# A change to a kernel

A Trainium2 kernel in raw Bass. Each change is traced through the code before it is run; then its result is given, and at the end why.

## The inputs

From the reference program:

~~~python
D_MODEL = 1024
BATCH = 1
SEQ = 1024
DEPTH = 2
N_MIXERS = 2
PLE_DIM = 256
ROPE_THETA = 10000.0
NORM_EPS = 1e-6
Q_BLOCK = 128
MLA_HEADS = 8
MLA_Q_RANK = 256
MLA_KV_RANK = 256
MLA_NOPE_DIM = 128
MLA_ROPE_DIM = 64
MLA_V_DIM = 128
MLA_WIDTH = MLA_HEADS * MLA_V_DIM
MLA_SPLITS = [MLA_Q_RANK, MLA_Q_RANK + MLA_KV_RANK, MLA_Q_RANK + MLA_KV_RANK + MLA_ROPE_DIM]
MLA_IN = MLA_Q_RANK + MLA_KV_RANK + MLA_ROPE_DIM + MLA_WIDTH
DSA_HEADS = 8
DSA_KV_HEADS = 2
DSA_HEAD_DIM = 128
DSA_WIDTH = DSA_HEADS * DSA_HEAD_DIM
IDX_HEADS = 8
IDX_DIM = 64
TOPK_MAX = 256
DSA_SIZES = [DSA_WIDTH, DSA_KV_HEADS * DSA_HEAD_DIM, DSA_KV_HEADS * DSA_HEAD_DIM,
             IDX_HEADS * IDX_DIM, IDX_DIM, IDX_HEADS, DSA_WIDTH]
DSA_SPLITS = [int(v) for v in np.cumsum(DSA_SIZES)[:-1]]
DSA_IN = int(sum(DSA_SIZES))
N_MLA_LAYERS = (DEPTH + 1) // 2
N_DSA_LAYERS = DEPTH // 2
kernel_name = "hybrid_mla_dsa_gated_ple"
_drawn_inputs = setup_inputs
def setup_inputs(seed: int = 0) -> dict:
    key = jax.random.key(seed)
    ks = jax.random.split(key, 20)
    def w(k, shape, fan_in):
        return jax.random.normal(k, shape, jnp.float32) * (fan_in ** -0.5)
    def gain(k, shape):
        return 1.0 + 0.02 * jax.random.normal(k, shape, jnp.float32)
    x = jax.random.normal(ks[0], (BATCH, SEQ, D_MODEL), jnp.float32)
    p = jax.random.normal(ks[1], (DEPTH, BATCH, SEQ, PLE_DIM), jnp.float32)
    offset = jax.random.randint(ks[2], (BATCH, 1), 0, 1024, dtype=jnp.int32)
    positions = jnp.arange(SEQ, dtype=jnp.int32)[None, :] + offset
    return {
        "x": x,
        "p": p,
        "positions": positions,
        "norm_in": gain(ks[3], (DEPTH, D_MODEL)),
        "mla_w_in": w(ks[4], (N_MLA_LAYERS, D_MODEL, MLA_IN), D_MODEL),
        "mla_q_norm": gain(ks[5], (N_MLA_LAYERS, MLA_Q_RANK)),
        "mla_kv_norm": gain(ks[6], (N_MLA_LAYERS, MLA_KV_RANK)),
        "mla_w_uq": w(ks[7], (N_MLA_LAYERS, MLA_Q_RANK, MLA_HEADS * (MLA_NOPE_DIM + MLA_ROPE_DIM)), MLA_Q_RANK),
        "mla_w_uk": w(ks[8], (N_MLA_LAYERS, MLA_KV_RANK, MLA_HEADS, MLA_NOPE_DIM), MLA_KV_RANK),
        "mla_w_uv": w(ks[9], (N_MLA_LAYERS, MLA_KV_RANK, MLA_HEADS, MLA_V_DIM), MLA_KV_RANK),
        "mla_w_out": w(ks[10], (N_MLA_LAYERS, MLA_WIDTH, D_MODEL), MLA_WIDTH),
        "dsa_w_in": w(ks[11], (N_DSA_LAYERS, D_MODEL, DSA_IN), D_MODEL),
        "dsa_w_out": w(ks[12], (N_DSA_LAYERS, DSA_WIDTH, D_MODEL), DSA_WIDTH),
        "ple_w_proj": w(ks[13], (DEPTH, PLE_DIM, D_MODEL), PLE_DIM),
        "ple_norm": gain(ks[14], (DEPTH, D_MODEL)),
        "ple_w_gate": w(ks[15], (DEPTH, D_MODEL, D_MODEL), D_MODEL),
        "final_norm": gain(ks[16], (D_MODEL,)),
    }
def setup_inputs(seed=0):
    import zlib
    import numpy as np
    out = dict(_drawn_inputs(seed))
    spreads = {}
    factors = {'norm_in': 8.0,
     'mla_q_norm': 8.0,
     'mla_kv_norm': 8.0,
     'ple_norm': 78.048,
     'final_norm': 23.399}
    for name, (base, spread) in spreads.items():
        noise = np.random.default_rng([zlib.crc32(name.encode()), seed]).standard_normal(out[name].shape)
        drawn = base * np.exp(spread * noise) if base else spread * noise
        out[name] = __import__('jax').numpy.asarray(drawn.astype(out[name].dtype))
    for name, factor in factors.items():
        out[name] = (out[name] * factor).astype(out[name].dtype)
    return out
~~~

## The kernel

This version passes the check below. Parts that the changes do not touch are left out, as marked.

~~~python
from contextlib import ExitStack
import numpy as np
import concourse.bass as bass
from concourse import mybir
ALU = mybir.AluOpType
ACT = mybir.ActivationFunctionType
F32 = mybir.dt.float32
F32R = mybir.dt.float32r
U32 = mybir.dt.uint32
I32 = mybir.dt.int32
AX_X = mybir.AxisListType.X
P = 128
S = 1024
D = 1024
T = S // P
KD = D // P
# ... lines 17 to 29 left out
FULL = TOPK // P
PLE = 256
# ... lines 32 to 60 left out
DMA_SEMS = (["raw_ld%d" % i for i in range(RAW_SLOTS)] + ["x_ld%d" % t for t in range(T)] +
            ["const_ld", "gain", "z_st0", "z_st1", "z_ld", "xin0", "xin1", "p_ld0", "p_ld1",
             "x2_st", "st0", "st1", "cs_st", "cs_ld", "t2_ld", "k0_ld", "lat_ld", "pe_st", "pe_ld0", "pe_ld1", "out_st"])
PLAIN_SEMS = ["a_full", "b_full", "hi", "lo", "sq", "rstd", "xn", "w", "zs", "rot_in", "rot",
# ... lines 65 to 68 left out
def plan():
    steps, now = [], {n: 0 for n in DMA_SEMS + PLAIN_SEMS}
    bank_free = {b: [] for b in range(8)}
    ring_at = {"A": 0, "B": 0}
    read_by = {}
    granules = [0]
    def add(kind, incs=None, ring=None, jobs=0, freed=None, wide=False, **kw):
        s = Step()
        s.kind, s.before = kind, dict(now)
        for n, k in (incs or {}).items():
            now[n] += k * (16 if n in DMA_SEMS else 1)
        s.after = dict(now)
        s.n = dict(kw)
        s.banks, s.free = [], []
        for j in range(jobs):
            if wide:
                first = (ring_at[ring] + 1) // 2 * 2 % 4
                ring_at[ring] = first + 2
                first += 4 if ring == "B" else 0
                banks = [first, first + 1]
            else:
                banks = [ring_at[ring] % 4 + (4 if ring == "B" else 0)]
                ring_at[ring] += 1
            need = {}
            for b in banks:
                for n, v in bank_free[b]:
                    need[n] = max(need.get(n, 0), v)
            s.banks.append(banks[0])
            s.free.append(sorted(need.items()))
            for b in banks:
                bank_free[b] = [(n, s.before[n] + j + 1) for n in freed]
        steps.append(s)
        return s
    def w(chunk, d):
        lay, i, name, src, c0, n, buf = chunk
# ... lines 104 to 129 left out
    def small_w(kind, res, pieces=2, **kw):
        return [small_piece(kind, res, k, **kw) for k in range(pieces)]
    lo_at = {}
# ... lines 133 to 140 left out
    def split4(src, slot, ready, cols=CW, **kw):
        return add("split4", {"b_full": 1, "hi": 1, "lo": 1}, ring="B", jobs=1, freed=["lo"],
                   src=src, slot=slot, ready=ready, cols=cols, **kw)
# ... lines 144 to 155 left out
        read_by[RES[c[6]]] = ("a_full", s.after["a_full"])
# ... lines 157 to 161 left out
    def z_chunk(lay, i, base, prefetch=True, extra=None):
# ... lines 163 to 169 left out
    def rope_job(lay, i, job, slot, extra_inc=None, **kw):
# ... lines 171 to 201 left out
    for t in range(T):
# ... lines 203 to 208 left out
        proj(0, 0, t, ["xn"], {"sq": 2, "rstd": 1, "xn": 1}, slot=t % 2)
        if t + 2 < T:
            norm_b(t + 2, t % 2, normed[t + 2])
    latent_rows = now["xn"]
    read_by["G"] = ("xn", now["xn"])
    tb = add("tables", {"stage": 2, "trig": 2, "cs_st": 1})
    fk = [key_job(0, 1, job).after["fk"] for job in range(2)]
    rots = []
    def z0_extra(k):
        if k in (0, 1):
# ... lines 219 to 246 stand in the diff
        n = att["n"]
        att["n"] += 1
        s = add("S", {"a_full": 1, "nb": 1}, ring="A", jobs=1, freed=["ex" if lay == 0 else "nb"], wide=True,
                lay=lay, h=h, qb=qb, ps=n % 3, q_ready=q_ready, pe_ld=pe_at[h] if lay == 0 else 0)
        return dict(lay=lay, ps=n % 3, qb=qb, bank=s.banks[0], nb=s.after["nb"])
    def e_step(args):
        return add("E", {"ex": 1, "pn": 1}, **args).after["pn"]
    def t_step(lay, h, qb, pn, ps):
        jobs = qb // 4 + 1
        s = add("T", {"b_full": jobs, "hi": jobs, "lo": jobs}, ring="B", jobs=jobs, freed=["lo"],
                lay=lay, qb=qb, pn=pn, ps=ps, pbuf=order.index(qb) // 2 % 2)
        return s.after["lo"]
    def pv_step(lay, h, g, pt_ready, v_ready, z_ld):
        s = add("PV", {"b_full": 1, "og": 1}, ring="B", jobs=1, freed=["og"], lay=lay, h=h, g=g,
                pbuf=order.index(2 * g) // 2 % 2, ready=max(pt_ready, v_ready), z_ld=z_ld)
        read_by["G"] = ("og", s.after["og"])
        return s
    def hproj(h, names):
        for j, name in enumerate(names):
            s = add("hproj", {"b_full": 1, "hi": 1, "lo": 1}, ring="B", jobs=1, freed=["lo"], h=h, name=name, j=j if name == "v" else j % 2,
                    w_ready=head_w[{"q": 0, "k": 1, "v": 2}[name]], c_ready=lo_at["cT"])
        read_by["headW"] = ("b_full", s.after["b_full"])
        read_by["ring1"] = ("b_full", s.after["b_full"])
        return s.after["lo"]
    def z_load(lay, h):
        s = add("z_load", {"z_ld": 1}, lay=lay, h=h, reader=read_by.get("G"),
# ... lines 273 to 285 stand in the diff
        lo = {}
        for i, qb in enumerate(order):
            if i >= 2:
                ps = att["n"] % 3
                args = s_step(0, h, qb, max(qk_ready, lo_at["kpeT"]))
                lo[i - 2] = t_step(0, h, order[i - 2], *pn[i - 2])
                pn[i] = (e_step(args), ps)
            if more and (i in (3, 5) or (i == 6 and h % 2)):
                head_w[i // 2 - 1] = small_piece("head_w", "headW", i // 2 - 1, h=h + 1)
            if i in (5, 7):
                pv_step(0, h, order[i - 5] // 2, lo[i - 4], v_ready, zl)
        read_by["kpe"] = ("a_full", now["a_full"])
# ... lines 298 to 301 left out
        if h + 2 < HEADS:
            pe_at[h + 2] = pe_load(h + 2)
        if more:
            hproj(h + 1, ["q", "q"])
        t_step(0, h, order[6], *pn[6])
        lo[7] = t_step(0, h, order[7], *pn[7])
        if more:
            qk_ready = hproj(h + 1, ["k", "k"])
        pv_step(0, h, order[4] // 2, lo[5], v_ready, zl)
# ... lines 311 to 313 left out
        if more:
            first_rows(h + 1, 1)
            if h % 2:
                v_ready = hproj(h + 1, ["v"] * 4)
    def tail(lay, wo0, last_gain, pa_reader):
# ... lines 319 to 326 left out
        def xin(t, j):
            return add("xin", {"xin%d" % (n[0] % 2): 1}, lay=lay, t=t, j=j, slot=n[0] % 2,
                       wait_add=(now["xadd"] - 1) if n[0] >= 2 else None, rows_free=rows_free,
                       x2=now["x2_st"])
        p_at = {}
# ... lines 332 to 336 left out
        for j in range(2):
            prev = None
            for t in range(T):
# ... lines 340 to 342 left out
                if j == 0 and t == 2:
                    ppw[1] = small_w("ple_w", "kpe", lay=lay, j=1)[-1]
# ... lines 345 to 350 left out
                if j == 1:
# ... lines 352 to 354 left out
                    prev = (t, a.after["xn"])
        last_rows = prev
        read_by["G"] = ("xn", now["xn"])
# ... lines 358 to 360 left out
        for j in range(2):
            prev = None
            for t in range(T):
                p_load(n + 1)
                if next_chunk(lay, gj + j):
                    w(next_chunk(lay, gj + j), t)
# ... lines 367 to 375 stand in the diff
                        t=t, j=j, slot=n % 2, ready=pt.after["lo"], w_ready=ppw[j], sg=s.after["sg"])
                read_by["headW" if j == 0 else "kpe"] = ("b_full", q.after["b_full"])
                if n == 0:
                    norm_b(last_rows[0], 0, last_rows[1])
                n += 1
                if j == 1 and lay == 0:
# ... lines 382 to 385 left out
                    prev = (t, a.after["xn"])
# ... lines 387 to 393 left out
        read_by["G"] = ("xn", now["xn"])
        return prev
    cs = add("cs_load", {"cs_ld": 1}, pn=now["b_full"])
    last_rows = tail(0, 4, "in1", ("lo", now["lo"]))
# ... lines 398 to 417 left out
    rot = {FULL: qi_job(FULL)}
# ... lines 419 to 487 left out
    k_ready, v_ready = {}, {}
# ... lines 489 to 492 left out
        v_ready[g] = s.after["lo"]
# ... lines 494 to 498 left out
        hh, g, lo = ready_pv.pop(0)
# ... lines 500 to 504 left out
        lo = t_step(1, hh, qq, pn, ps)
# ... lines 506 to 545 left out
def build(nc, x, p, positions, norm_in, w_in0, q_norm, kv_norm, w_uq, w_uk, w_uv, w_out0, w_in1, w_out1,
# ... lines 547 to 552 left out
    with ExitStack() as ctx:
# ... lines 554 to 556 left out
        ring = [sb("ring_hi", 2 * KD * CW, F32R), sb("ring_lo", 2 * KD * CW, F32R)]
        kpe = [sb("kpe_hi", S, F32R), sb("kpe_lo", S, F32R)]
        head_w = [sb("head_w_hi", 1024, F32R), sb("head_w_lo", 1024, F32R)]
        p_t = [sb("p_t_hi", PLE, F32R), sb("p_t_lo", PLE, F32R)]
        ident_r = sb("ident_r", P, F32R)
        tri_r = sb("tri_r", P, F32R)
        xr = sb("xr", T * D)
        raw = sb("raw", RAW_SLOTS * CW)
        p0 = sb("p0", 1024)
        p1 = sb("p1", 1024)
        cs = sb("cs", 1024)
        t2 = sb("t2", 1024)
        gz = sb("gz", 1024)
        ident = sb("ident", P)
# ... lines 571 to 577 left out
        sem = {n: ctx.enter_context(nc.semaphore(n)) for n in DMA_SEMS + PLAIN_SEMS}
# ... lines 579 to 597 left out
        def bank(b, n=CW):
            return psum[:, b * CW:b * CW + n]
# ... lines 600 to 635 left out
        def score_at(t, c0=0, n=None):
# ... lines 637 to 650 left out
        def split_dest(s, part):
            dest = s.n["dest"]
# ... lines 653 to 666 left out
        def _(sp):
            for s in steps:
# ... lines 669 to 671 left out
                elif k == "small_loads":
# ... lines 673 to 675 left out
                    sp.dma_start(t2[:, 0:RANK], q_norm.partition_broadcast(P)).then_inc(sem["lat_ld"], 16)
                    sp.dma_start(t2[:, RANK:2 * RANK], kv_norm.partition_broadcast(P)).then_inc(sem["lat_ld"], 16)
                elif k == "load_x":
                    t = n["t"]
                    sp.dma_start(xr[:, t * D:(t + 1) * D], x[t * P:(t + 1) * P, :]).then_inc(sem["x_ld%d" % t], 16)
                elif k == "pe_split":
                    sp.wait_ge(sem["lo"], s.after["lo"])
                    t = n["t"]
                    sp.dma_start(pe_dram[:, :, t * P:(t + 1) * P],
                                 t2[:].rearrange("p (h s) -> p h s", s=P)).then_inc(sem["pe_st"], 16)
                elif k == "pe_load":
                    sp.wait_ge(sem["pe_st"], n["stored"])
                    sp.wait_ge(sem["a_full"], n["reader"])
                    h = n["h"]
                    sp.dma_start(region(h % 2, PE0, 0, S).bitcast(F32),
                                 pe_dram[:, h, :]).then_inc(sem["pe_ld%d" % (h % 2)], 16)
                elif k in ("w", "w_first", "head_w", "ple_w", "pe_w"):
# ... lines 693 to 697 left out
                    if k in ("w", "w_first"):
                        d = n["d"]
                        sp.dma_start(dst[:, 0:n["cols"]],
                                     weights[n["src"]][d * P:(d + 1) * P, n["c0"]:n["c0"] + n["cols"]]).then_inc(ld, 16)
# ... lines 702 to 723 left out
                    sp.dma_start(gz[:], gains[n["which"]].partition_broadcast(P)).then_inc(sem["gain"], 16)
# ... lines 725 to 728 left out
                    sp.wait_ge(sem["b_full"], n["pn"])
# ... lines 730 to 736 left out
                                 (gz, p0)[n["lay"]][:, n["slot"] * CW:(n["slot"] + 1) * CW]).then_inc(sem["z_st%d" % n["slot"]], 16)
                elif k == "proj" and n["name"] in ("q", "kv"):
                    sp.wait_ge(sem["rot"], s.after["rot"])
# ... lines 740 to 744 left out
                    sp.dma_start(dst, p1[:, n["slot"] * CW:(n["slot"] + 1) * CW]).then_inc(sem["st%d" % n["slot"]], 16)
# ... lines 746 to 750 left out
                    sp.dma_start(gz[:], z_dram[n["lay"]][h * P:(h + 1) * P, :]).then_inc(sem["z_ld"], 16)
                elif k == "xin":
                    sp.wait_ge(sem["b_full"], n["rows_free"])
# ... lines 754 to 758 left out
                    src = x if n["lay"] == 0 else x2_dram
                    sp.dma_start(p1[:, n["slot"] * CW:(n["slot"] + 1) * CW],
                                 src[t * P:(t + 1) * P, j * CW:(j + 1) * CW]).then_inc(sem["xin%d" % n["slot"]], 16)
# ... lines 762 to 769 stand in the diff
                    sp.dma_start(x2_dram[t * P:(t + 1) * P, :], xr[:, t * D:(t + 1) * D]).then_inc(sem["x2_st"], 16)
                elif k == "t2_load":
                    sp.wait_ge(sem[n["reader"][0]], n["reader"][1])
                    sp.wait_ge(sem["st0"], n["stored"][0])
# ... lines 774 to 778 left out
                    sp.dma_start(t2[:].rearrange("p (t c) -> p t c", c=P),
# ... lines 780 to 785 left out
                elif k == "store_out":
                    sp.wait_ge(sem["fin"], n["fin"])
                    t = n["t"]
                    sp.dma_start(out[t * P:(t + 1) * P, :], xr[:, t * D:(t + 1) * D]).then_inc(sem["out_st"], 16)
# ... lines 790 to 847 left out
        def _(act_e):
            def split_hi(s, j, dst, src):
                act_e.wait_ge(sem["b_full"], s.before["b_full"] + j + 1)
                nc.scalar.activation(dst, src, ACT.Copy).then_inc(sem["hi"], 1)
            for s in steps:
                k, n = s.kind, s.n
                if k in ("norm_a", "final"):
                    t = n["t"]
                    act_e.wait_ge(sem[n["ready"][0]] if k == "norm_a" else sem["xadd"],
# ... lines 857 to 860 left out
                elif k == "w_first":
                    slot = n["g"] % RAW_SLOTS
                    act_e.wait_ge(sem["raw_ld%d" % slot], s.after["raw_ld%d" % slot])
                    nc.scalar.activation(w_at(0, n["buf"], n["d"], 0, CW), raw[:, slot * CW:(slot + 1) * CW],
                                         ACT.Copy).then_inc(sem["w_hi"], 1)
# ... lines 866 to 874 left out
                elif k == "tables":
                    for i in range(2):
                        act_e.wait_ge(sem["stage"], s.before["stage"] + i + 1)
                        nc.scalar.activation(cs[:, (1 - i) * CW:(2 - i) * CW], p1[:, i * CW:(i + 1) * CW],
                                             ACT.Sin).then_inc(sem["trig"], 1)
                elif k == "pe_split":
                    if s.before["pe_st"]:
                        act_e.wait_ge(sem["pe_st"], s.before["pe_st"])
                    for j in range(2):
                        act_e.wait_ge(sem["b_full"], s.before["b_full"] + j + 1)
                        nc.scalar.activation(t2[:, j * CW:(j + 1) * CW].bitcast(F32R), bank(s.banks[j]), ACT.Copy,
                                             scale=MLA_SCALE).then_inc(sem["hi"], 1)
                elif k == "bit":
                    act_e.wait_ge(sem["cand"], s.after["cand"])
                    act_e.wait_ge(sem["lo"], s.before["lo"])
                    for t in ACT_TILES:
                        i = SEARCH.index(t)
                        if s.before["tally"] or t != ACT_TILES[0]:
                            act_e.wait_ge(sem["tally"], s.before["tally"] + ACT_TILES.index(t))
# ... lines 894 to 896 left out
                elif k == "silu_room":
                    act_e.wait_ge(sem["rot"], n["rot"])
                elif k == "proj":
                    name, b = n["name"], s.banks[0]
                    if name == "z":
                        slot = n["slot"]
                        act_e.wait_ge(sem["a_full"], s.after["a_full"])
                        if s.before["z_st%d" % slot]:
                            act_e.wait_ge(sem["z_st%d" % slot], s.before["z_st%d" % slot])
                        nc.scalar.activation((gz, p0)[n["lay"]][:, slot * CW:(slot + 1) * CW], bank(b),
                                             ACT.Silu).then_inc(sem["zs"], 1)
                    elif name in ("kpe", "kiwi"):
                        act_e.wait_ge(sem["a_full"], s.after["a_full"])
                        if name == "kpe":
                            act_e.wait_ge(sem["trig"], s.before["trig"])
                        else:
                            act_e.wait_ge(sem["xn"], s.before["xn"])
                        nc.scalar.activation((p1, gz)[n["lay"]][:, n["slot"] * CW:(n["slot"] + 1) * CW], bank(b),
                                             ACT.Copy).then_inc(sem["fk"], 1)
                    elif name == "c":
                        act_e.wait_ge(sem["a_full"], s.after["a_full"])
                        for r in range(2):
                            c = n["job"] * D + CW + r * RANK
                            nc.scalar.activation(xr[:, c:c + RANK], bank(b)[:, r * RANK:(r + 1) * RANK], ACT.Square,
                                                 accum_out=lat_ms[:, 2 * n["slot"] + r:2 * n["slot"] + r + 1]).then_inc(sem["sq"], 1)
                    elif name == "gate":
                        act_e.wait_ge(sem["a_full"], s.after["a_full"])
                        act_e.wait_ge(sem["xadd"], n["wait_add"])
                        nc.scalar.activation(p1[:, n["slot"] * CW:(n["slot"] + 1) * CW], bank(b),
                                             ACT.Sigmoid).then_inc(sem["sg"], 1)
                    elif name == "kv":
                        act_e.wait_ge(sem["a_full"], s.after["a_full"])
                        if n["st_before"]:
                            act_e.wait_ge(sem["st%d" % n["slot"]], n["st_before"])
# ... lines 931 to 937 stand in the diff
                    act_e.wait_ge(sem["b_full"], s.after["b_full"])
                    nc.scalar.activation(region(0, at, j * CW, CW), bank(b), ACT.Copy,
                                         scale=MLA_SCALE if name == "q" else 1.0).then_inc(sem["hi"], 1)
                elif k == "idx":
                    for j in range(2):
                        act_e.wait_ge(sem["b_full"], s.before["b_full"] + j + 1)
                        last_use = s.before["sc"] + j - (1 if n["keys"] > CW else 3)
                        if n["k"] >= 4:
                            act_e.wait_ge(sem["sc"], last_use)
                        elif n["k"] + j == 0:
                            act_e.wait_ge(sem[n["gfree"][0]], n["gfree"][1])
                        nc.scalar.activation(relu_slot(n["k"] + j, n["keys"]), bank(s.banks[j], n["keys"]), ACT.Relu,
                                             scale=IDX_SCALE).then_inc(sem["relu"], 1)
                elif k == "E":
                    ps, keys = n["ps"], (n["qb"] + 1) * P
                    src = bank(n["bank"], keys) if n["lay"] == 0 else rows[ps][:, 0:keys]
                    act_e.wait_ge(sem["nb"], n["nb"])
                    if n["lay"] == 0 and ps == 2:
                        act_e.wait_ge(sem["cs_st"], 16)
# ... lines 957 to 959 left out
                elif k == "T":
                    for j, b in enumerate(s.banks):
                        kts = min(4, n["qb"] + 1 - 4 * j)
                        split_hi(s, j, pt_tiles(0, n["pbuf"], n["qb"], 4 * j, kts), in4(bank(b, kts * P)))
                elif k == "og_split":
                    t = n["t"]
                    act_e.wait_ge(sem["og"], s.after["og"])
                    act_e.wait_ge(sem["b_full"], n["act_free"])
                    nc.scalar.activation(act_tile(0, t), in4(xr[:, t * D:(t + 1) * D]), ACT.Copy).then_inc(sem["hi"], 1)
                elif k == "v_split":
                    act_e.wait_ge(sem["t2_ld"], n["ld"])
                    act_e.wait_ge(sem["a_full"], n["act_free"])
                    nc.scalar.activation(v1(0, n["g"], 0, S), t2[:], ACT.Copy).then_inc(sem["hi"], 1)
        @block.vector
        def _(dve):
# ... lines 975 to 979 left out
            def split_lo(s, j, dst, src, hi):
                dve.wait_ge(sem["hi"], s.before["hi"] + j + 1)
                nc.vector.tensor_tensor(dst, src, hi.bitcast(F32), ALU.subtract).then_inc(sem["lo"], 1)
            def rotate(s, src, groups, half, c_ap, s_ap, dsts):
                pa = p0[:, 0:2 * groups * half].rearrange("p (g u e) -> p g u e", u=2, e=half)
                pb = p0[:, CW:CW + 2 * groups * half].rearrange("p (g u e) -> p g u e", u=2, e=half)
                if s.before["rot"]:
                    dve.wait_ge(sem["rot"], s.before["rot"])
                nc.vector.tensor_tensor(pa, src, c_ap, ALU.mult)
                nc.vector.tensor_tensor(pb, src, s_ap, ALU.mult).then_inc(sem["rot_in"], 1)
                dve.wait_ge(sem["rot_in"], s.after["rot_in"])
                for dst in dsts:
                    nc.vector.tensor_tensor(dst[:, :, 0, :], pa[:, :, 0, :], pb[:, :, 1, :], ALU.subtract)
                    last = nc.vector.tensor_tensor(dst[:, :, 1, :], pa[:, :, 1, :], pb[:, :, 0, :], ALU.add)
                last.then_inc(sem["rot"], 1)
# ... lines 995 to 1002 left out
            for s in steps:
                k, n = s.kind, s.n
                if k == "norm_a":
# ... lines 1006 to 1008 left out
                    nc.vector.scalar_tensor_tensor(rows[slot][:], xr[:, t * D:(t + 1) * D], rs[:, t:t + 1], gz[:],
                                                   ALU.mult, ALU.mult).then_inc(sem["xn"], 1)
# ... lines 1011 to 1027 left out
                elif k == "split4":
                    split_lo(s, 0, split_dest(s, 1), in4(bank(s.banks[0])), split_dest(s, 0))
                elif k == "qi_split":
                    for j in range(2):
                        at = head_w[n["slot"]][64:128, j * CW:(j + 1) * CW]
                        split_lo(s, j, at, bank(s.banks[j])[64:128, :], at)
                elif k == "tables":
                    c1, c2, c3 = two_pi_parts()
                    back = t2[:, 0:CW]
                    dve.wait_ge(sem["const_ld"], 32)
                    dve.wait_ge(sem["hi"], s.before["hi"])
                    dve.wait_ge(sem["xn"], s.before["xn"])
                    linked(nc.vector.tensor_copy(posf, pos_i[:]))
                    ang = t2[:, CW:2 * CW]
# ... lines 1042 to 1045 left out
                    for i in range(2):
                        turns = p1[:, i * CW:(i + 1) * CW]
                        linked(nc.vector.tensor_scalar(turns, ang, 1.0 / TWO_PI, 0.25 * i, ALU.mult, ALU.add))
                        linked(nc.vector.tensor_scalar(turns, turns, 12582912.0, -12582912.0, ALU.add, ALU.add))
                        linked(nc.vector.scalar_tensor_tensor(back, turns, -c1, ang, ALU.mult, ALU.add))
# ... lines 1051 to 1062 stand in the diff
                    for j in range(2):
                        at = t2[64:128, j * CW:(j + 1) * CW]
                        dve.wait_ge(sem["hi"], s.before["hi"] + j + 1)
                        nc.vector.scalar_tensor_tensor(at.bitcast(F32R), bank(s.banks[j])[64:128, :], MLA_SCALE, at,
                                                       ALU.mult, ALU.subtract).then_inc(sem["lo"], 1)
                elif k == "proj":
                    name, b = n["name"], s.banks[0]
                    if name in ("qi", "kv", "q"):
# ... lines 1071 to 1073 left out
                        if name == "qi":
                            dve.wait_ge(sem["cs_ld"], n["cs"])
                            dve.wait_ge(sem["hi"], s.before["hi"])
                            dup = p1[:].rearrange("p (g r u e) -> p g r u e", r=2, u=2, e=32)
                            rotate(s, bank(b).rearrange("p (g u e) -> p g u e", u=2, e=32), 8, 32,
# ... lines 1079 to 1089 left out
                    elif name == "c":
# ... lines 1091 to 1098 left out
                        last.then_inc(sem["xn"], 1)
                    elif name == "wo":
                        dve.wait_ge(sem["a_full"], s.after["a_full"])
                        dve.wait_ge(sem["xin%d" % n["slot"]], n["xin"])
                        c = n["job"] * D + n["j"] * CW
                        nc.vector.tensor_tensor(xr[:, c:c + CW], bank(b), p1[:, n["slot"] * CW:(n["slot"] + 1) * CW],
                                                ALU.add).then_inc(sem["xadd"], 1)
                elif k == "key_back":
                    b, job = s.banks[0], n["job"]
                    dve.wait_ge(sem["b_full"], s.after["b_full"])
# ... lines 1109 to 1115 left out
                    dup = (p1, t2)[n["lay"]][:, job * CW:(job + 1) * CW].rearrange(
                        "p (t r u e) -> p t r u e", t=4, r=2, u=2)
                    rotate(s, v[:, :, 0:64].rearrange("p t (u e) -> p t u e", u=2), 4, 32,
                           trig_tiles(cos_all, 4 * job), trig_tiles(sin_all, 4 * job),
                           [dup[:, :, r] for r in range(2)])
                elif k == "pp":
                    dve.wait_ge(sem["sg"], n["sg"])
                    dve.wait_ge(sem["b_full"], s.after["b_full"])
                    st = p1[:, n["slot"] * CW:(n["slot"] + 1) * CW]
                    nc.vector.tensor_tensor(st, bank(s.banks[0]), st, ALU.mult).then_inc(sem["pp"], 1)
                    dve.wait_ge(sem["pp"], s.after["pp"])
# ... lines 1127 to 1133 stand in the diff
                    if name == "q":
                        dve.wait_ge(sem["hi"], s.after["hi"])
                        nc.vector.scalar_tensor_tensor(region(1, at, j * CW, CW), bank(b), MLA_SCALE,
                                                       region(0, at, j * CW, CW).bitcast(F32),
                                                       ALU.mult, ALU.subtract).then_inc(sem["lo"], 1)
                    else:
                        split_lo(s, 0, region(1, at, j * CW, CW), bank(b), region(0, at, j * CW, CW))
                elif k == "idx":
                    t = n["t"]
                    dst = score_at(t)
                    dve.wait_ge(sem["widx"], s.before["widx"])
                    for j in range(2):
                        h = n["h"] + j
                        dve.wait_ge(sem["relu"], s.before["relu"] + j + 1)
                        if n["k"] + j == 0:
                            dve.wait_ge(sem["x2_st"], n["x2"])
                        else:
                            dve.wait_ge(sem["sc"], s.before["sc"] + j)
# ... lines 1152 to 1220 left out
                elif k == "sel":
# ... lines 1222 to 1225 left out
                    if t > FULL:
                        dve.wait_ge(sem["found"], s.before["found"])
# ... lines 1228 to 1232 left out
                elif k == "mask":
                    t = n["t"]
                    if n["first"]:
                        dve.wait_ge(sem["a_full"], n["a_full"])
                        dve.wait_ge(sem["found"], s.before["found"])
                        dve.wait_ge(sem["z_st0"], s.before["z_st0"])
                        dve.wait_ge(sem["z_st1"], s.before["z_st1"])
# ... lines 1240 to 1262 left out
                    dve.wait_ge(sem["b_full"], s.after["b_full"])
# ... lines 1264 to 1267 left out
                elif k == "og_split":
                    t = n["t"]
                    dve.wait_ge(sem["hi"], s.after["hi"])
                    nc.vector.tensor_tensor(act_tile(1, t), in4(xr[:, t * D:(t + 1) * D]), act_tile(0, t).bitcast(F32),
                                            ALU.subtract).then_inc(sem["lo"], 1)
                elif k == "v_split":
                    dve.wait_ge(sem["hi"], s.after["hi"])
                    nc.vector.tensor_tensor(v1(1, n["g"], 0, S), t2[:], v1(0, n["g"], 0, S).bitcast(F32),
                                            ALU.subtract).then_inc(sem["lo"], 1)
        @block.tensor
        def _(pe):
# ... lines 1279 to 1282 left out
            def bank_free(s, j=0):
                for name, v in s.free[j]:
                    pe.wait_ge(sem[name], v)
            for s in steps:
                k, n = s.kind, s.n
                if k == "norm_b":
                    pe.wait_ge(sem["xn"], n["xn"])
# ... lines 1290 to 1296 left out
                        last.then_inc(sem["b_full"], 1)
# ... lines 1298 to 1307 left out
                    last.then_inc(sem["b_full"], 1)
                elif k == "qi_split":
                    pe.wait_ge(sem["rot"], n["rot"])
# ... lines 1311 to 1315 left out
                        last.then_inc(sem["b_full"], 1)
# ... lines 1317 to 1323 left out
                    last.then_inc(sem["b_full"], 1)
                elif k == "pe_proj":
                    t = n["t"]
                    pe.wait_ge(sem["w"], n["w_ready"])
                    pe.wait_ge(sem["lo"], n["c_ready"])
                    bank_free(s)
                    for r in range(2):
                        last = product(bank(s.banks[0]),
                                       lambda part: ring[part][:, CT0 + r * S + t * P:CT0 + r * S + (t + 1) * P],
                                       lambda part: head_w[part][:, r * CW:(r + 1) * CW], r == 0, r == 1)
                    last.then_inc(sem["b_full"], 1)
                elif k == "pe_split":
                    pe.wait_ge(sem["rot"], n["rot"])
                    for j in range(2):
                        bank_free(s, j)
                        for i in range(4):
                            c = (4 * j + i) * P
                            last = nc.tensor.transpose(bank(s.banks[j])[:, i * P:(i + 1) * P], p1[:, c:c + P], ident[:])
                        last.then_inc(sem["b_full"], 1)
                elif k == "proj":
                    name, b, buf = n["name"], s.banks[0], n["buf"]
                    bank_free(s)
                    pe.wait_ge(sem["lo"], n["act"])
                    if n["half"] is not None:
                        half, m = n["half"], n["job"] % 4 if name == "z" else 0
                        for d in range(KD):
                            pe.wait_ge(sem[n["w_ready"][d][0]], n["w_ready"][d][1])
                            last = product(bank(b), lambda part: w_at(part, buf, d, m * P, P),
                                           lambda part: act_at(part, d, half * CW, CW), d == 0, d == KD - 1)
                    else:
                        t = n["job"]
                        for d in range(KD):
                            pe.wait_ge(sem[n["w_ready"][d][0]], n["w_ready"][d][1])
# ... lines 1357 to 1369 stand in the diff
                    bank_free(s)
                    wp = head_w if n["j"] == 0 else kpe
                    for r in range(2):
                        last = product(bank(s.banks[0]), lambda part: p_t[part][:, r * P:(r + 1) * P],
                                       lambda part: wp[part][:, r * CW:(r + 1) * CW], r == 0, r == 1)
                    last.then_inc(sem["b_full"], 1)
                elif k == "hproj":
                    b, j, name = s.banks[0], n["j"], n["name"]
                    pe.wait_ge(sem["w"], n["w_ready"])
                    pe.wait_ge(sem["lo"], n["c_ready"])
                    bank_free(s)
                    if name in ("q", "k"):
                        off, step, lat = {"q": (0, 128, 0), "k": (512, 128, 2)}[name]
                        for r in range(2):
                            last = product(bank(b), lambda part: head_w[part][:, off + r * step:off + r * step + P],
                                           lambda part: ring[part][:, CT0 + (lat + r) * S + j * CW:CT0 + (lat + r) * S + (j + 1) * CW],
                                           r == 0, r == 1)
                    else:
                        for i in range(2):
                            kt = 2 * j + i
                            for r in range(2):
                                last = product(bank(b)[:, i * 256:(i + 1) * 256],
                                               lambda part: ring[part][:, CT0 + (2 + r) * S + kt * P:CT0 + (2 + r) * S + (kt + 1) * P],
                                               lambda part: p_t[part][:] if r == 0 else head_w[part][:, 768:1024],
                                               r == 0, r == 1)
                    last.then_inc(sem["b_full"], 1)
                elif k == "idx":
                    t = n["t"]
                    pe.wait_ge(sem["lo"], n["q_ready"])
                    bank_free(s, 0)
                    bank_free(s, 1)
# ... lines 1401 to 1405 left out
                                last = nc.tensor.matmul(psum[:, at:at + kn], qi_at(t, n["h"] + j),
                                                        kpe[part][:, k0:k0 + kn], start=part == 1, stop=part == 0)
                            if k0 + kn == n["keys"]:
                                last.then_inc(sem["b_full"], 1)
# ... lines 1410 to 1417 stand in the diff
                        cn = min(CW, keys - c0)
                        dst = psum[:, s.banks[0] * CW + c0:s.banks[0] * CW + c0 + cn]
                        if lay == 0:
# ... lines 1421 to 1426 stand in the diff
                                                        stop=part == 0 and not diag)
                            if diag:
                                last = nc.tensor.matmul(dst[:, cn - P:cn], ident_r[:], tri_r[:], start=False, stop=True)
                        else:
                            g = n["h"] // GROUP
                            last = product(dst, lambda part: qT1(part, n["h"] % 2, qb * P, P),
                                           lambda part: kT1(part, g, c0, cn), True, True)
                    last.then_inc(sem["a_full"], 1)
                elif k == "T":
                    pe.wait_ge(sem["pn"], n["pn"])
                    for j, b in enumerate(s.banks):
                        bank_free(s, j)
                        for i in range(min(4, n["qb"] + 1 - 4 * j)):
                            c = (4 * j + i) * P
                            last = nc.tensor.transpose(bank(b)[:, i * P:(i + 1) * P], rows[n["ps"]][:, c:c + P], ident[:])
                        last.then_inc(sem["b_full"], 1)
                elif k == "PV":
                    g, lay = n["g"], n["lay"]
                    pe.wait_ge(sem["lo"], n["ready"])
                    bank_free(s)
                    kts = 2 * g + 2
                    for kt in range(kts):
                        c0 = max(0, kt - 2 * g) * P
                        vals = ((lambda part: region(part, V0, kt * 256 + n["h"] % 2 * P, P)) if lay == 0
                                else (lambda part: v1(part, n["h"] // GROUP, kt * P, P)))
                        last = product(bank(s.banks[0])[:, c0:256], vals,
                                       lambda part: pt_at(part, n["pbuf"], kt, c0, 256 - c0), kt == 0, kt == kts - 1)
                    last.then_inc(sem["b_full"], 1)
NAMES = ["x", "p", "positions", "norm_in", "mla_w_in", "mla_q_norm", "mla_kv_norm", "mla_w_uq", "mla_w_uk",
         "mla_w_uv", "mla_w_out", "dsa_w_in", "dsa_w_out", "ple_w_proj", "ple_norm", "ple_w_gate", "final_norm"]
def kernel(**inputs):
    import concourse.bacc as bacc
# ... lines 1459 to 1464 stand in the diff
         for n, a in arrays.items()}
    out = nc.dram_tensor("out", (1, S, D), F32, kind="ExternalOutput").ap()
    build(nc, h["x"][0], h["p"].rearrange("l b s c -> (l b) s c"), h["positions"], h["norm_in"],
# ... lines 1468 to 1471 left out
    r = run(nc, [{"in_" + n: a for n, a in arrays.items()}], core_ids=[0])
    return r.results[0]["out"]
~~~

## The check

Each version is built for the chip and then run in the instruction-level simulator with its race detector on. The run must end, and the outputs must be finite and agree with the reference within bounds. A version can fail by a data race, a semaphore race, a deadlock, NaN or inf, wrong values, a read of memory that it has not written, or a refusal by the build. The simulator fills memory that was never written with NaN and refuses most reads of bytes that still belong to an earlier tile.

## Change 1, to the kernel above

~~~diff
--- before.py
+++ after.py
@@ -219,28 +219,37 @@
             rots.append(key_back(0, k, fk[k], trig=tb.after["trig"]).after["rot"])
         elif k in (2, 3):
             lo_at["kpeT"] = key_split(0, k - 2, rots[k - 2])
-        elif k >= 8:
-            if k < 12:
-                for t in (2 * k - 16, 2 * k - 15):
-                    lo_at["cT%d" % t] = split4("xr", 0, ("xn", latent_rows), dest="cT", t=t).after["lo"]
-            if k == 12:
-                lo_at["cT"] = lo_at["cT7"]
-            for t in {9: [0], 10: [1], 11: [2], 12: [3], 13: [4, 5], 14: [6, 7]}.get(k, []):
-                pe_job(t)
+        elif k in (7, 8):
+            for t in range(4 * (k - 7), 4 * (k - 6)):
+                lo_at["cT"] = lo_at["cT%d" % t] = split4("xr", 0, ("xn", latent_rows), dest="cT", t=t).after["lo"]
+        if 8 <= k < 15:
+            pe_job(k - 8)
+            if k > 8:
+                pe_split(k - 9)
+            pe_turn(k - 8)
+        if k == 14:
+            pe_job(7)
+            head_w.update(enumerate(small_w("head_w", "headW", pieces=3, h=0)))
+        if k == 15:
+            pe_split(6)
+            pe_turn(7)
     def pe_job(t):
-        rot = add("pe_proj", {"b_full": 1, "rot_in": 1, "rot": 1}, ring="B", jobs=1, freed=["rot_in"], t=t,
-                  w_ready=pe_w[-1], c_ready=lo_at["cT%d" % t], split=now["hi"])
+        s = add("pe_proj", {"b_full": 1}, ring="B", jobs=1, freed=["rot_in"], t=t,
+                w_ready=pe_w[-1], c_ready=lo_at["cT%d" % t])
+        pe_full[t] = (s.banks[0], s.after["b_full"])
+        read_by["headW"] = ("b_full", s.after["b_full"])
+    pe_full, pe_rot, head_w = {}, {}, {}
+    def pe_turn(t):
+        pe_rot[t] = add("pe_turn", {"rot_in": 1, "rot": 1}, t=t, bank=pe_full[t][0], full=pe_full[t][1]).after["rot"]
+    def pe_split(t):
         add("pe_split", {"b_full": 2, "hi": 2, "lo": 2, "pe_st": 1}, ring="B", jobs=2, freed=["lo"], t=t,
-            rot=rot.after["rot"])
-        read_by["headW"] = ("b_full", rot.after["b_full"])
+            rot=pe_rot[t])
     def pe_load(h):
         return add("pe_load", {"pe_ld%d" % (h % 2): 1}, h=h, stored=now["pe_st"],
                    reader=now["a_full"]).after["pe_ld%d" % (h % 2)]
     z_chunk(0, 2, 0, extra=z0_extra)
     pe_w = small_w("pe_w", "headW", pieces=2)
     z_chunk(0, 3, CW, prefetch=False, extra=z0_extra)
-    head_w = dict(enumerate(small_w("head_w", "headW", pieces=3, h=0)))
-    pe_at = {h: pe_load(h) for h in range(2)}
     att = {"n": 0}
     order = [6, 7, 0, 1, 4, 5, 2, 3]
     def s_step(lay, h, qb, q_ready):
@@ -273,13 +282,15 @@
                 stored=(now["z_st0"], now["z_st1"]))
         return s.after["z_ld"]
     qk_ready = hproj(0, ["q", "q", "k", "k"])
+    pe_split(7)
+    pe_at = {h: pe_load(h) for h in range(2)}
+    v_ready = hproj(0, ["v"] * 4)
     pn = {}
     def first_rows(h, i):
         ps = att["n"] % 3
         pn[i] = (e_step(s_step(0, h, order[i], max(qk_ready, lo_at["kpeT"]))), ps)
     first_rows(0, 0)
     first_rows(0, 1)
-    v_ready = hproj(0, ["v"] * 4)
     for h in range(HEADS):
         zl = z_load(0, h)
         more = h + 1 < HEADS
@@ -367,9 +378,9 @@
                     if j == 1:
                         w(next_chunk(1, 0), t)
                 pslot = n % 2
-                pt = add("p_split", {"b_full": 1, "hi": 1, "lo": 1}, ring="B", jobs=1,
-                         freed=["lo"], lay=lay, t=t, slot=pslot, p_ld=p_at[n])
-                read_by["pst%d" % pslot] = ("b_full", pt.after["b_full"])
+                pt = add("p_split", {"hi": 1, "lo": 1}, lay=lay, t=t, slot=pslot, p_ld=p_at[n],
+                         pp_done=now["b_full"])
+                read_by["pst%d" % pslot] = ("lo", pt.after["lo"])
                 s = proj(lay, gj + j, t, ["sg"], {"sg": 1}, slot=n % 2, j=j,
                          wait_add=now["xadd"] - 1)
                 q = add("pp", {"b_full": 1, "pp": 1, "xadd": 1}, ring="B", jobs=1, freed=["pp"],
@@ -762,8 +773,9 @@
                 elif k == "p_load":
                     sp.wait_ge(sem[n["reader"][0]], n["reader"][1])
                     t = n["t"]
-                    sp.dma_start(t2[:, n["slot"] * PLE:(n["slot"] + 1) * PLE],
-                                 p[n["lay"], t * P:(t + 1) * P, :]).then_inc(sem["p_ld%d" % n["slot"]], 16)
+                    sp.dma_start(t2[:, n["slot"] * PLE:(n["slot"] + 1) * PLE].rearrange("p (r s) -> p r s", r=2),
+                                 p[n["lay"]].rearrange("(r p) s -> p r s", p=P)[:, :, t * P:(t + 1) * P]
+                                 ).then_inc(sem["p_ld%d" % n["slot"]], 16)
                 elif k == "save_x":
                     sp.wait_ge(sem["xadd"], n["ready"])
                     t = n["t"]
@@ -931,7 +943,10 @@
                         c = n["slot"] * CW + 256
                         nc.scalar.activation(p1[:, c:c + 256], bank(b)[:, 256:512], ACT.Copy).then_inc(sem["vcopy"], 1)
                 elif k == "p_split":
-                    split_hi(s, 0, p_t[0][:], bank(s.banks[0], PLE))
+                    act_e.wait_ge(sem["p_ld%d" % n["slot"]], n["p_ld"])
+                    act_e.wait_ge(sem["b_full"], n["pp_done"])
+                    nc.scalar.activation(p_t[0][:], t2[:, n["slot"] * PLE:(n["slot"] + 1) * PLE],
+                                         ACT.Copy).then_inc(sem["hi"], 1)
                 elif k == "hproj":
                     b, j, name = s.banks[0], n["j"], n["name"]
                     at = {"q": Q0, "k": K0, "v": V0}[name]
@@ -1051,12 +1066,12 @@
                         linked(nc.vector.scalar_tensor_tensor(back, turns, -c2, back, ALU.mult, ALU.add))
                         linked(nc.vector.scalar_tensor_tensor(back, turns, -c3, back, ALU.mult, ALU.add))
                         nc.vector.tensor_scalar(turns, back, 0.25 * i * TWO_PI, None, ALU.add).then_inc(sem["stage"], 1)
-                elif k == "pe_proj":
-                    t = n["t"]
-                    dve.wait_ge(sem["b_full"], s.after["b_full"])
-                    dve.wait_ge(sem["hi"], n["split"])
+                elif k == "pe_turn":
+                    t = n["t"]
+                    dve.wait_ge(sem["b_full"], n["full"])
+                    dve.wait_ge(sem["hi"], s.before["hi"])
                     dup = p1[:].rearrange("p (g r u e) -> p g r u e", r=2, u=2, e=32)
-                    rotate(s, bank(s.banks[0]).rearrange("p (g u e) -> p g u e", u=2, e=32), 8, 32,
+                    rotate(s, bank(n["bank"]).rearrange("p (g u e) -> p g u e", u=2, e=32), 8, 32,
                            trig_tile(cos_all, t, 2, 8), trig_tile(sin_all, t, 2, 8),
                            [dup[:, :, r] for r in range(2)])
                 elif k == "pe_split":
@@ -1127,7 +1142,7 @@
                     c = n["t"] * D + n["j"] * CW
                     nc.vector.tensor_tensor(xr[:, c:c + CW], xr[:, c:c + CW], st, ALU.add).then_inc(sem["xadd"], 1)
                 elif k == "p_split":
-                    split_lo(s, 0, p_t[1][:], bank(s.banks[0], PLE), p_t[0][:])
+                    split_lo(s, 0, p_t[1][:], t2[:, n["slot"] * PLE:(n["slot"] + 1) * PLE], p_t[0][:])
                 elif k == "hproj":
                     b, j, name = s.banks[0], n["j"], n["name"]
                     at = {"q": Q0, "k": K0, "v": V0}[name]
@@ -1357,13 +1372,6 @@
                             last = product(bank(b), lambda part: act_at(part, d, t * P, P),
                                            lambda part: w_at(part, buf, d, 0, CW), d == 0, d == KD - 1)
                     last.then_inc(sem["a_full"], 1)
-                elif k == "p_split":
-                    pe.wait_ge(sem["p_ld%d" % n["slot"]], n["p_ld"])
-                    bank_free(s)
-                    for i in range(2):
-                        c = n["slot"] * PLE + i * P
-                        last = nc.tensor.transpose(bank(s.banks[0])[:, i * P:(i + 1) * P], t2[:, c:c + P], ident[:])
-                    last.then_inc(sem["b_full"], 1)
                 elif k == "pp":
                     pe.wait_ge(sem["lo"], n["ready"])
                     pe.wait_ge(sem["w"], n["w_ready"])
@@ -1410,8 +1418,6 @@
                 elif k == "S":
                     lay, qb = n["lay"], n["qb"]
                     pe.wait_ge(sem["lo"], n["q_ready"])
-                    if lay == 0:
-                        pe.wait_ge(sem["pe_ld%d" % (n["h"] % 2)], n["pe_ld"])
                     bank_free(s)
                     keys = (qb + 1) * P
                     for c0 in range(0, keys, CW):
@@ -1421,6 +1427,8 @@
                             diag = c0 + cn == keys
                             product(dst, lambda part: region(part, Q0, qb * P, P),
                                     lambda part: region(part, K0, c0, cn), True, False)
+                            if c0 == 0:
+                                pe.wait_ge(sem["pe_ld%d" % (n["h"] % 2)], n["pe_ld"])
                             for part in (1, 0):
                                 last = nc.tensor.matmul(dst, region(n["h"] % 2, PE0, qb * P, P),
                                                         kpe[part][:, c0:c0 + cn], start=False,
@@ -1459,6 +1467,7 @@
     from concourse.bass_utils import run_bass_kernel_spmd as run
     nc = bacc.Bacc("TRN2", target_bir_lowering=False, num_devices=1)
     arrays = {n: np.ascontiguousarray(inputs[n]) for n in NAMES}
+    arrays["p"] = np.ascontiguousarray(np.asarray(inputs["p"]).transpose(0, 1, 3, 2))
     half = np.float32(NFREQ)
     arrays["freqs"] = (1.0 / (np.float32(10000.0) ** (np.arange(NFREQ, dtype=np.float32) / half))).astype(np.float32)
     h = {n: nc.dram_tensor("in_" + n, a.shape, mybir.dt.from_np(a.dtype), kind="ExternalInput").ap()
~~~

### Trace

1. Hunks in order.
   - `z0_extra`: cT splits move to k=7,8. The latent rotary work is cut into `pe_job`, `pe_turn` and `pe_split` (ring B banks, `rot_in`, `rot`, p0, p1, t2). The head 0 weight load moves to k=14.
   - `pe_split(7)` and the `pe_load` calls go after the q/k `hproj`, and the v `hproj` goes before `first_rows`.
   - `p_split` loses its PSUM job, and its reader becomes `lo`.
   - `p_load` reads a transposed p.
   - The ACT and DVE `p_split` read t2; the PE branch is gone.
   - DVE gets `pe_turn`.
   - The `pe_ld` wait moves inside S.
   - The host transposes p.

2. Names. `pe_full`, `pe_rot`, `head_w`, `pe_turn` and `pe_split` are bound before `z_chunk(0, 2, 0, extra=z0_extra)` runs, so the closures resolve. `pe_w` is bound between the two chunks. `pe_job(0)` is called at k=8, in the second chunk, if k is the z job number 0..15, as the cases 0..15 and `m = job % 4` suggest.

3. Does the bank release still name the right increment? `freed=["rot_in"]` stores `before["rot_in"] + 1` at `pe_job`, which no longer increments it.
   - k=8: job 0, turn 0. The next `rot_in` is turn 0.
   - k=11: job 3, split 2, turn 3. Split adds no `rot_in`, so the next is turn 3.
   - k=14: job 6, split 5, turn 6, job 7. The value stored by job 7 is one past turn 6, which is turn 7 at k=15. Only z projections, weight pieces and split 6 stand between, and a z projection increments `a_full` and `zs`.
   
   The release values are exact.

4. Can a held bank be overwritten? Call job 6's bank b modulo four. Split 5 takes b+1 and b+2, job 7 b+3, split 6 b and b+1. Bank b waits for turn 6's `rot_in`, and b+1 for split 5's `lo`. The first `hproj` jobs take b+2 and b+3, and b+3 waits for turn 7. DVE alone reads a `pe_job` bank, through `n["bank"]`, after `dve.wait_ge(sem["b_full"], n["full"])`. No PE write can meet that read.

5. p1 is a single buffer. Turn t writes it while split t-1's PE transposes read it. `dve.wait_ge(sem["hi"], s.before["hi"])` includes split t-1's two `hi`, because `pe_split(k - 9)` is added before `pe_turn(k - 8)`. Each `hi` follows ACT's wait for `b_full`, so the transposes have completed. For turn 0 the same count covers `key_split`, which read p1's keys. For turn 7, split 6 is already in the plan. p0 is held by the `rot` wait in `rotate`, and its read after write by `s.after["rot_in"]`, which belongs to the `pe_turn` step.

6. Deadlock among these? At k=11 PE runs job 3, then split 2, which waits for turn 2's `rot`, an earlier DVE step. DVE does split 2's `lo`, then turn 3. At the end PE reaches split 7 after `hproj`, while DVE did turn 7 before `hproj`. Every wait names an earlier step or a previous stage of its own step.

7. t2 and pe_dram. ACT's split waits for `pe_st` of all earlier stores; SP waits for split's `lo`. `pe_load` is now added after `pe_split(7)`, so `stored=now["pe_st"]` counts all eight stores, 128. Its target held activations that the z projections read, and `reader=now["a_full"]` still covers them.

8. Split 7 now runs close to attention. E writes `rows[ps]`, which plausibly are p0, p1 and cs (the definition is left out). ACT reaches E after its own split 7 copies, which waited for `b_full`; PE's transposes waited for turn 7's `rot`. Thus p1's readers, p0's rotation and the cs tables are finished. In cs's case the `cs_st` wait also remains.

9. headW. `pe_job(7)` sets the reader at k=14 just before `small_w("head_w", ...)`. The conversion step is left out; it takes the reader from `read_by`, as the resource name implies. Job 7 is the last reader of the pe weights, since turns and splits do not use them. Head 0's v matrix also needs p_t, whose only readers come later. The v `hproj` before `first_rows` waits for `head_w[2]`; V0 was read by nothing in between.

10. cT at k=7. `hproj` records ring1 as the cT holder, so chunk 3, live during the old k=8..11 splits, must lie in ring 0, and chunk 2 likely in ring1. Do the k=7 writes meet chunk 2's last weight reads? ACT writes only after the transposes' `b_full`, and the Trainium skill's page "TensorE: Matmul & The Clock Gate" has matmuls complete in program order. If `extra` follows the projection in `z_chunk`, job 7's matmuls are done. Lines 163 to 169 are left out; were `extra` called before the projection, this would race. Printed lines do not decide it. The readiness of latents is kept by `("xn", latent_rows)`.

11. p layout. The host array is (2,1,256,1024), and `(l b) s c` gives [2,256,1024]. `(r p) s -> p r s` gives [128,2,1024], sliced at t*P to [128,2,128]; the destination is 256 columns viewed [128,2,128]. Element (p,r,s) is feature r*128+p at token t*128+s, exactly what the two transposes produced. The partition is dim 0 and the last dim is contiguous, 512 bytes. DRAM reads have no PSUM involvement.

12. p_t overwrite. Previously PE order protected p_t against the last `pp`. Now ACT waits `pp_done=now["b_full"]`. At n=0 that covers the last v `hproj` reads; at n=5 it covers pp 4; at n=7 it covers pp 6. DVE's write of `p_t[1]` follows `hi`. `pp` waits `ready=pt.after["lo"]`, so both halves are present. Operands are SBUF on partitions 0 to 127 with F32R outputs, legal for both engines, and start in one quadrant.

13. t2 slots. `p_load(n+1)` overwrites the slot of p_split n-1, and waits for its `lo`. That increment follows DVE's read, which followed ACT's through `hi`, so both readers are covered. `p_ld` is awaited by ACT, and DVE gets it through `hi`. Could a later t2 writer rely on `b_full` only? Each last p_split is followed by a pp whose `b_full` required its `lo`, so such a wait still covers it. The first `p_load` reader is in left-out lines, unchanged.

14. The S wait. The product reads Q0 and K0; the first PE0 read follows `if c0 == 0: pe.wait_ge(...)`. The loop begins at c0=0, and c0=512 follows on the same queue. Layer 1 never read it. Accumulation flags are untouched: the product starts the group and the PE0 matmuls use `start=False`.

15. Weighing. No printed line gives a fault. The riskiest access is the k=7 write of cT over the chunk 2 weights, closed by PE order plus `b_full` provided `extra` follows the projection. Next is p_t, closed by `pp_done`. A pass is forecast, with the remaining doubt on a race at k=7.

Verdict before the run: it passes the check (chance of passing: 82 in 100).

### Result

The version passed the check. It also gave the right result on a Trainium2 chip.

## Why change 1 passed

A near version failed with a data race:

~~~text
RaceCondition: Single-core race (core 0)
WRITE(p1) without proper synchronization with prior op READ(p1) which is PE instruction #605, but this WRITE is only synchronized with PE instructions through #604.
Prior Instruction I-8040 :  PE Matmult wait:S[lo]>=25 out=[dt.float32@psum_set+3072:[[4096, 128], [1, 128]]] in=[dt.float32@ident_set:[[128, 128], [1, 128]], dt.float32@p1_set:[[1024, 128], [1, 128]]] start_tensor_calc=True stop_tensor_calc=True is_transpose=True tile_size=(128, 128) tile_position=(0, 0) 
[cut]
~~~

From that version to this one:

~~~diff
--- before.py
+++ after.py
@@ -227,4 +227,5 @@
             if k > 8:
                 pe_split(k - 9)
+            pe_turn(k - 8)
         if k == 14:
             pe_job(7)
@@ -232,13 +233,16 @@
         if k == 15:
             pe_split(6)
+            pe_turn(7)
     def pe_job(t):
-        s = add("pe_proj", {"b_full": 1, "rot_in": 1, "rot": 1}, ring="B", jobs=1, freed=["rot_in"], t=t,
+        s = add("pe_proj", {"b_full": 1}, ring="B", jobs=1, freed=["rot_in"], t=t,
                 w_ready=pe_w[-1], c_ready=lo_at["cT%d" % t])
-        pe_rot[t] = s.after["rot"]
+        pe_full[t] = (s.banks[0], s.after["b_full"])
         read_by["headW"] = ("b_full", s.after["b_full"])
-    pe_rot, pe_hi, head_w = {}, {}, {}
+    pe_full, pe_rot, head_w = {}, {}, {}
+    def pe_turn(t):
+        pe_rot[t] = add("pe_turn", {"rot_in": 1, "rot": 1}, t=t, bank=pe_full[t][0], full=pe_full[t][1]).after["rot"]
     def pe_split(t):
-        pe_hi[t] = add("pe_split", {"b_full": 2, "hi": 2, "lo": 2, "pe_st": 1}, ring="B", jobs=2, freed=["lo"], t=t,
-                       rot=pe_rot[t]).after["hi"]
+        add("pe_split", {"b_full": 2, "hi": 2, "lo": 2, "pe_st": 1}, ring="B", jobs=2, freed=["lo"], t=t,
+            rot=pe_rot[t])
     def pe_load(h):
         return add("pe_load", {"pe_ld%d" % (h % 2): 1}, h=h, stored=now["pe_st"],
@@ -1063,10 +1067,10 @@
                         linked(nc.vector.scalar_tensor_tensor(back, turns, -c3, back, ALU.mult, ALU.add))
                         nc.vector.tensor_scalar(turns, back, 0.25 * i * TWO_PI, None, ALU.add).then_inc(sem["stage"], 1)
-                elif k == "pe_proj":
-                    t = n["t"]
-                    dve.wait_ge(sem["b_full"], s.after["b_full"])
+                elif k == "pe_turn":
+                    t = n["t"]
+                    dve.wait_ge(sem["b_full"], n["full"])
                     dve.wait_ge(sem["hi"], s.before["hi"])
                     dup = p1[:].rearrange("p (g r u e) -> p g r u e", r=2, u=2, e=32)
-                    rotate(s, bank(s.banks[0]).rearrange("p (g u e) -> p g u e", u=2, e=32), 8, 32,
+                    rotate(s, bank(n["bank"]).rearrange("p (g u e) -> p g u e", u=2, e=32), 8, 32,
                            trig_tile(cos_all, t, 2, 8), trig_tile(sin_all, t, 2, 8),
                            [dup[:, :, r] for r in range(2)])
~~~

The tight spot is p1, a single buffer. `rotate` for latent tile t writes it while split t-1's PE transposes may still be reading it. What keeps it right is `dve.wait_ge(sem["hi"], s.before["hi"])` in `pe_turn`, together with the plan order `pe_split(k - 9)` then `pe_turn(k - 8)`. Because the split is added first, `s.before["hi"]` includes its two `hi`, and ACT gives each of those only after waiting for the transposes' `b_full`.

In the near version the rotation belonged to the `pe_proj` step, which was added before `pe_split(k - 9)`. The wait line was the same, but its count stopped short of that split. DVE waited for `b_full` of the new projection, and PE issues that projection ahead of the split's transposes. The message fits: the WRITE(p1) is ordered only through PE #604, likely the projection's last matmul, while #605 is a transpose reading `p1_set`. Which tile the pair belongs to is not named.

The rule comes from the code and the message: a wait orders a write only after the reads that its count includes. The moved bank release stays exact, since `before["rot_in"] + 1` at each `pe_job` is still the matching turn.

The trace in hindsight. The forecast was right. Step 5 decided it: it names the p1 overlap and closes it with the `hi` count and the order of split and turn, which is exactly what separates the two versions. Steps 3 and 4 recount correctly, job 7's early release value and the banks b to b+3 included. 

Step 15 ranked the write of cT at k=7 as riskiest, whereas the near version broke at p1. Step 10 rested on left-out lines for the place of `extra` and for the ring of chunk 2; step 8 guessed the buffers of `rows`; steps 7, 9 and 13 leaned on unseen region, piece and reader lines. The pass raised no race in any of these places in the simulator, and the chip run gave the right result.

To carry over. When a software-pipelined plan takes wait counts from a snapshot at the time a step is added, check for each moved producer that its snapshot is taken after the step whose reads of the single buffer it must outlast. A projection that PE issues before those reads cannot stand in for them.
